# A change to a kernel

A Trainium2 kernel in raw Bass for eight cores. Each change is traced through the code before it is run; then its result is given, and at the end why.

## The inputs

From the reference program:

~~~python
D_MODEL = 1024
BATCH = 8
SEQ = 2048
DEPTH = 1
SSM_WIDTH = D_MODEL // 2
SSM_GROUP = 16
SSM_GROUPS = SSM_WIDTH // SSM_GROUP
SSM_STATE = 64
HEAD_DIM = 64
ATTN_SLOTS = (D_MODEL // 2) // HEAD_DIM
ATTN_PATTERNS = ((128, 1), (512, 4), (2048, 16))
N_PATTERNS = len(ATTN_PATTERNS)
N_Q_HEADS = ATTN_SLOTS * N_PATTERNS
ATTN_WIDTH = ATTN_SLOTS * HEAD_DIM
ROPE_THETA = 500000.0
ROPE_DIM = HEAD_DIM // 4
BAND_BLOCK = 64
N_BRANCHES = 2
EPS = 1e-6
NEG_INF = -1e30
COL_SIZES = (SSM_WIDTH, SSM_WIDTH, N_Q_HEADS * HEAD_DIM, ATTN_WIDTH, ATTN_WIDTH, ATTN_WIDTH, N_BRANCHES * D_MODEL)
IN_WIDTH = int(sum(COL_SIZES))
SPLITS = tuple(int(s) for s in np.cumsum(COL_SIZES)[:-1])
def setup_inputs(seed: int = 0) -> dict:
    key = jax.random.key(seed)
    ks = jax.random.split(key, 20)
    f32 = jnp.float32
    G, P, H = SSM_GROUPS, SSM_STATE, SSM_GROUP
    nrm = lambda k, shape, scale: jax.random.normal(k, shape, f32) * scale
    x = jax.random.normal(ks[0], (BATCH, SEQ, D_MODEL), f32)
    norm_w = 1.0 + nrm(ks[1], (DEPTH, D_MODEL), 0.02)
    w_in = nrm(ks[2], (DEPTH, D_MODEL, IN_WIDTH), D_MODEL ** -0.5)
    b_gate = nrm(ks[3], (DEPTH, N_BRANCHES * D_MODEL), 0.02)
    q_norm_w = 1.0 + nrm(ks[4], (DEPTH, HEAD_DIM), 0.02)
    k_norm_w = 1.0 + nrm(ks[5], (DEPTH, HEAD_DIM), 0.02)
    ssm_lam_re = -0.5 + nrm(ks[6], (DEPTH, 2, G, P), 0.01)
    ssm_lam_im = jnp.pi * jnp.arange(P, dtype=f32)[None, None, None, :] + nrm(ks[7], (DEPTH, 2, G, P), 0.01)
    ssm_log_dt = jax.random.uniform(ks[8], (DEPTH, 2, G), f32, math.log(1e-3), math.log(1e-1))
    ssm_b_re = nrm(ks[9], (DEPTH, 2, G, P, H), (2.0 * H) ** -0.5)
    ssm_b_im = nrm(ks[10], (DEPTH, 2, G, P, H), (2.0 * H) ** -0.5)
    ssm_c_re = nrm(ks[11], (DEPTH, 2, G, H, P), (P / 2.0) ** -0.5)
    ssm_c_im = nrm(ks[12], (DEPTH, 2, G, H, P), (P / 2.0) ** -0.5)
    ssm_d = 1.0 + nrm(ks[13], (DEPTH, SSM_WIDTH), 0.1)
    w_glu = nrm(ks[14], (DEPTH, SSM_WIDTH, 2 * SSM_WIDTH), SSM_WIDTH ** -0.5)
    b_glu = nrm(ks[15], (DEPTH, 2 * SSM_WIDTH), 0.02)
    w_proj_ssm = nrm(ks[16], (DEPTH, SSM_WIDTH, D_MODEL), SSM_WIDTH ** -0.5)
    w_proj_attn = nrm(ks[17], (DEPTH, ATTN_WIDTH, D_MODEL), ATTN_WIDTH ** -0.5)
    w_out = nrm(ks[18], (DEPTH, D_MODEL, D_MODEL), D_MODEL ** -0.5)
    return {"x": x, "norm_w": norm_w, "w_in": w_in, "b_gate": b_gate,
            "q_norm_w": q_norm_w, "k_norm_w": k_norm_w,
            "ssm_lam_re": ssm_lam_re, "ssm_lam_im": ssm_lam_im, "ssm_log_dt": ssm_log_dt,
            "ssm_b_re": ssm_b_re, "ssm_b_im": ssm_b_im, "ssm_c_re": ssm_c_re, "ssm_c_im": ssm_c_im,
            "ssm_d": ssm_d, "w_glu": w_glu, "b_glu": b_glu,
            "w_proj_ssm": w_proj_ssm, "w_proj_attn": w_proj_attn, "w_out": w_out}
~~~

## The kernel

This version passes the check below. Parts that the changes do not touch are left out, as marked.

~~~python
import math
import numpy as np
import ml_dtypes
import concourse.bass as bass
import concourse.mybir as mybir
from concourse.bass_utils import run_bass_kernel_spmd
F32 = mybir.dt.float32
BF16 = mybir.dt.bfloat16
I32 = mybir.dt.int32
AF = mybir.ActivationFunctionType
ALU = mybir.AluOpType
AX = mybir.AxisListType
L = 2048
D = 1024
EPS = 1e-6
NCORES = 8
GELU = AF.Gelu_apprx_tanh
TWO_PI = 2 * math.pi
def host_consts():
    c = {}
    ident = np.eye(128, dtype=np.float32)
    c["c_ident"] = ident.astype(ml_dtypes.bfloat16)
    c["c_jdent"] = np.ascontiguousarray(ident[:, ::-1]).astype(ml_dtypes.bfloat16)
    c["c_identf"] = ident.copy()
    k = np.arange(128)[:, None]
    q = np.arange(256)[None, :]
    band = (np.abs((q - 64) - k) <= 64).astype(np.float32)
    edge = [band[:, 192:256], band[:, 64:192], band[:, 0:64]]
    masks = [band[:, 192:256], band[:, 64:256], band, band, band[:, 0:192], band[:, 0:64]] + edge + edge + [band[:, 64:192]]
    c["c_band"] = np.concatenate(masks, axis=1).astype(ml_dtypes.bfloat16)
    inv = 500000.0 ** (-np.arange(0, 16, 2, dtype=np.float32) / 16.0)
    pos = np.arange(L, dtype=np.float32)
    ang = pos[:, None] * inv[None, :]
    cos = np.cos(ang).astype(np.float32)
    sin = np.sin(ang).astype(np.float32)
    cc = np.concatenate([cos, cos], axis=1).reshape(16, 128, 16).transpose(1, 0, 2)
    ss = np.concatenate([-sin, sin], axis=1).reshape(16, 128, 16).transpose(1, 0, 2)
    c["c_rope"] = np.ascontiguousarray(np.stack([cc, np.concatenate([ss[:, :, 8:], ss[:, :, :8]], axis=2)], axis=2))
    tau = np.zeros((128, 17, 2, 16), np.float32)
    for j in range(9):
        tau[:, j, 0], tau[:, j, 1] = j, 8 - j
    for i in range(8):
        tau[:, 9 + i, 0], tau[:, 9 + i, 1] = 7 - i, i
    c["c_tau"] = tau.reshape(128, 17, 32)
    return c
CONST_SPECS = [("c_ident", [128, 128], BF16), ("c_jdent", [128, 128], BF16), ("c_identf", [128, 128], F32),
               ("c_band", [128, 1664], BF16), ("c_rope", [128, 16, 2, 16], F32),
               ("c_tau", [128, 17, 32], F32)]
IN_SPECS = [("x", [L, D]), ("norm_w", [D]), ("w_in", [D, 6144]), ("b_gate", [2048]), ("q_norm_w", [64]),
            ("k_norm_w", [64]), ("ssm_lam_re", [2, 32, 64]), ("ssm_lam_im", [2, 32, 64]), ("ssm_log_dt", [2, 32]),
            ("ssm_b_re", [2, 32, 64, 16]), ("ssm_b_im", [2, 32, 64, 16]), ("ssm_c_re", [2, 32, 16, 64]),
            ("ssm_c_im", [2, 32, 16, 64]), ("ssm_d", [512]), ("w_glu", [512, 1024]), ("b_glu", [1024]),
            ("w_proj_ssm", [512, 1024]), ("w_proj_attn", [512, 1024]), ("w_out", [D, D])]
def key_tokens(o, j):
    if o == 0:
        return 128 * j, 1
    if o == 1:
        return 512 * (j % 4) + j // 4, 4
    return j, 16
def attention_groups():
    out = [("C", i) for i in range(4)]
    for qb in range(4):
        out += [(kind, qb) for kind in ("A", "B", "E", "F")]
    return out
def score_tiles(kind, i):
    if kind == "C":
        return [(2, r, r, 16, 128, 128 * (r - 4 * i)) for r in range(4 * i, 4 * i + 4)]
    if kind in "AB":
        js = ((4 * i - 1, 0), (4 * i, 64), (4 * i + 1, 256)) if kind == "A" else (
            (4 * i + 2, 0), (4 * i + 3, 256), (4 * i + 4, 448))
        out = []
        for j, col in js:
            lo, hi = max(128 * j - 64, 512 * i), min(128 * j + 192, 512 * i + 512)
            if 0 <= j <= 15:
                out.append((0, j, lo, 1, hi - lo, col))
        return out
    out = []
    for k, r in enumerate((0, 1) if kind == "E" else (2, 3)):
        for j, q0, n, col in ((i - 1, 0, 64, 0), (i, 0, 128, 64), (i + 1, 64, 64, 192)):
            if 0 <= j <= 3:
                out.append((1, 4 * r + j, 4 * (128 * i + q0) + r, 4, n, 256 * k + col))
    return out
def score_cols(kind, i, t):
    if kind in "EF":
        return t.rearrange("p h (k n) -> p h k n", k=2)[:, :, :, 64 if i == 0 else 0:192 if i == 3 else 256]
    if kind == "A":
        return t[:, :, 64 if i == 0 else 0:512]
    if kind == "B":
        return t[:, :, 0:448 if i == 3 else 512]
    return t
GLIST = attention_groups()
NG = 20
NP = 16
def early_ring():
    out = [("u", n) for n in range(16)] + [("ut", n) for n in range(16)]
    for q in range(4):
        out += [("zb", 4 * q + v) for v in range(4)] + [("bex", 4 * q + v) for v in range(4)]
    for n in range(16):
        out += [("sf", n), ("sb", n)]
    return out
def late_ring():
    out = []
    for blk, tbs in ((0, (1, 2)), (1, (0, 3))):
        for gb in range(8):
            out += [("yf", 8 * blk + gb), ("yb", 8 * blk + gb)]
        for i in range(8):
            out.append(("gelu", 8 * blk + i))
        for k in range(2):
            for v in range(4):
                out += [(kind, 8 * blk + 4 * k + v) for kind in ("glu_h1", "glu_sg", "glu_sz")]
    for tb in range(4):
        for n in range(8):
            out += [(kind, 8 * tb + n) for kind in ("mix_m1", "mix_m2", "mix_ga", "mix_gb")]
        out += [("mix_res", 8 * tb + i) for i in range(8)]
    return out
EARLY = early_ring()
LATE = late_ring()
EBANK = {key: m % 8 for m, key in enumerate(EARLY)}
LBANK = {key: m % 8 for m, key in enumerate(LATE)}
GLU_TB = (1, 2, 0, 3)
class Names:
    pass
def build():
    nc = bass.Bass("TRN2", target_bir_lowering=False, dynamic_dma_scratch_size=4096)
    T, A, V, G, Y = nc.tensor, nc.scalar, nc.vector, nc.gpsimd, nc.sync
    dr = {}
    for name, shape in IN_SPECS:
        dr[name] = nc.dram_tensor(name, shape, F32, kind="ExternalInput").ap()
    for name, shape, dt in CONST_SPECS:
        dr[name] = nc.dram_tensor(name, shape, dt, kind="ExternalInput").ap()
    out_d = nc.dram_tensor("out", [L, D], F32, kind="ExternalOutput").ap()
    vtok_d = [nc.dram_tensor("vtok%d" % i, [L, 128], BF16).ap() for i in range(4)]
    szb_d = nc.dram_tensor("szb_d", [4, 128, L], BF16).ap()
    ut_d = nc.dram_tensor("ut_d", [128, 8192], BF16).ap()
    kall_d = nc.dram_tensor("kall_d", [16, 32, 15, 16], BF16).ap()
    wa_d = [nc.dram_tensor("wa_d%d" % i, [128, 8, 5, 128], BF16).ap() for i in range(1, 4)]
    wza_d = nc.dram_tensor("wza_d", [128, 8, 512], BF16).ap()
    wg_d = [nc.dram_tensor("wg_d%d" % i, [128, 8, 512], BF16).ap() for i in range(4)]
    wglu_d = nc.dram_tensor("wglu_d", [128, 4, 1024], BF16).ap()
    wps_d = nc.dram_tensor("wps_d", [128, 4, 1024], BF16).ap()
    wpa_d = nc.dram_tensor("wpa_d", [128, 4, 1024], BF16).ap()
    wo_d = nc.dram_tensor("wo_d", [128, 8, 1024], BF16).ap()
    sems = {}
    def S(name):
        if name not in sems:
            sems[name] = nc.semaphore(name).__enter__()
        return sems[name]
    M = Names()
    psum = nc.psum_tensor("ps", [128, 8, 512], F32).__enter__()
    ps = [psum[:, i, :] for i in range(8)]
    def sb(name, at, shape, dt):
        return nc.alloc_sbuf_tensor_at(name, shape, dt, offset=at)
    at = 4224
    M.ident = sb("s_ident", at, [128, 128], BF16)
    M.jdent = sb("s_jdent", at + 256, [128, 128], BF16)
    M.identf = sb("s_identf", at + 512, [128, 128], F32)
    M.band = sb("s_band", at + 1024, [128, 1664], BF16)
    M.rope = sb("s_rope", at + 4352, [128, 16, 2, 16], F32)
    M.wqkb = sb("wqkb", at + 6400, [128, 8, 64], BF16)
    M.M8 = sb("M8", at + 7424, [128, 32, 2, 2], F32)
    M.zst = sb("zst", at + 7936, [128, 32, 2], F32)
    M.nst = [sb("nst%d" % i, at + 8192 + 128 * i, [128, 4, 8], F32) for i in range(4)]
    M.stat = sb("stat", at + 8704, [128, 16, 4], F32)
    M.bias = sb("bias", at + 8960, [128, 24], F32)
    M.bgate, M.bglu = M.bias[:, 0:16], M.bias[:, 16:24]
    M.eps = sb("eps", at + 9056, [128, 1], F32)
    M.dT = sb("dT", at + 9088, [16, 32], F32)
    XNT, HB_, QK0, QK1, VA0, VA1 = 13440, 46208, 62592, 78976, 95360, 113792
    WA_, TMP, P2_, PT_, RD_, SX_, CA_, SCAN = 132224, 142464, 154752, 162944, 167040, 169088, 202112, 220544
    M.xnT = sb("xnT", XNT, [128, 8, L], BF16)
    M.HB = [sb("HB%d" % i, HB_ + 4096 * i, [128, L], BF16) for i in range(4)]
    M.QKT = [sb("QKT%d" % i, (QK0, QK1)[i], [128, 4, L], BF16) for i in range(2)]
    M.VA = [sb("VA%d" % i, (VA0, VA1)[i], [128, 3, 16, 192], BF16) for i in range(2)]
    M.WA = sb("WA", WA_, [128, 8, 5, 128], BF16)
    M.sq = [sb("sq%d" % i, TMP + 2048 * i, [128, 8, 64], F32) for i in range(2)]
    M.qn = [sb("qn%d" % i, TMP + 4096 + 1024 * i, [128, 8, 64], BF16) for i in range(2)]
    M.qbf = [sb("qbf%d" % i, TMP + 6144 + 1024 * i, [128, 8, 64], BF16) for i in range(4)]
    M.rp = [sb("rp%d" % i, TMP + 10240 + 1024 * i, [128, 2, 8, 16], F32) for i in range(2)]
    M.P2 = sb("PW", P2_, [128, 2, L], BF16)
    M.PT = [sb("PT%d" % i, a, [128, 2, 512], BF16) for i, a in enumerate((PT_, PT_ + 2048, HB_ + 12288, WA_ + 8192))]
    M.rden = sb("rden", RD_, [128, 512], F32)
    M.SX = sb("SX", SX_, [128, 32, 2, 258], BF16)
    M.CAre = sb("CAre", CA_, [128, 32, 9, 16], BF16)
    M.NCAim = sb("NCAim", CA_ + 9216, [128, 32, 9, 16], BF16)
    M.PRD = [sb("PRD%d" % i, SCAN + 512 * i, [128, 32, 2, 2], F32) for i in range(2)]
    M.SUM = [sb("SUM%d" % i, SCAN + 1024 + 256 * i, [128, 32, 2], F32) for i in range(2)]
    M.NEWR = sb("NEWR", SCAN + 1536, [128, 3, 8, 32, 2], F32)
    M.xin = [sb("xin%d" % i, SX_ + 4096 * i, [128, D], F32) for i in range(4)]
    M.xnb = [sb("xnb%d" % i, SX_ + 16384 + 2048 * i, [128, D], BF16) for i in range(3)]
    M.normw = sb("normw", SX_ + 22528, [128, D], F32)
    M.junk = sb("junk", SX_ + 26624, [128, D], BF16)
    M.Braw = sb("Braw", SX_ + 28672, [128, 2, 32, 16], F32)
    M.U = sb("U", SX_, [128, 2, 32, 8, 16], BF16)
    M.wU = sb("wU", QK1, [128, 8, 512], BF16)
    M.wqk = sb("wqk", QK1 + 8192, [128, 2, 64], F32)
    M.brow = sb("brow", QK1 + 8704, [24, 128], F32)
    M.drow = sb("drow", QK1 + 9216, [32, 16], F32)
    M.ldt = sb("ldt", QK1 + 9280, [16, 2, 2], F32)
    M.Bex = sb("Bex", QK1, [128, 32, 2, 128], BF16)
    M.UT = sb("UT", HB_, [128, 32, 256], BF16)
    M.tau = sb("s_tau", HB_, [128, 17, 32], F32)
    M.pex = sb("pw_ex", HB_ + 2176, [128, 17, 32], F32)
    M.pan = sb("pw_an", HB_ + 4352, [128, 2, 17, 32], F32)
    M.pki = sb("pw_ki", HB_ + 8704, [128, 2, 17, 32], I32)
    M.pkf = sb("pw_kf", HB_ + 8704, [128, 2, 17, 32], F32)
    M.LL = sb("LL", HB_ + 13056, [16, 3, 2, 128], F32)
    M.DT = sb("DT", HB_ + 16128, [128, 32], F32)
    M.wzb = sb("wzb", VA1, [128, 8, 512], BF16)
    M.AR = sb("pwr", VA1 + 8192, [128, 17, 32], F32)
    M.AI = sb("pwi", VA1 + 10368, [128, 17, 32], F32)
    M.NAI = sb("pwn", VA1 + 12544, [128, 9, 32], F32)
    M.ZZ = sb("ZZ", VA1 + 13696, [128, 8, 32], F32)
    M.LRI = sb("LRI", VA1 + 14720, [128, 2, 32], F32)
    M.E1 = sb("E1", VA1 + 14976, [128, 2, 32], F32)
    M.szb = [sb("szb%d" % i, VA1 + 15232 + 1024 * i, [128, 512], BF16) for i in range(3)]
    M.BB = sb("BB", P2_, [128, 2, 32, 16], F32)
    M.CC = sb("CC", P2_ + 4096, [128, 2, 2, 4, 128], F32)
    M.BAq = sb("BAq", P2_ + 4096, [128, 2, 8, 8, 16], BF16)
    M.SC = [sb("SC%d" % i, PT_ + 2048 * i, [128, 4, 8, 16], F32) for i in range(2)]
    M.BBb = sb("BBb", RD_, [128, 2, 32, 16], BF16)
    M.SCG = [sb("SCG%d" % i, SCAN + 2304 * i, [128, 4, 9, 16], F32) for i in range(2)]
    M.CT = sb("CT", SCAN + 4608, [128, 2, 32, 16], F32)
    M.Kall = [sb("Kall%d" % i, HB_ + 4096 + 1920 * i, [16, 4, 15, 16], BF16) for i in range(2)]
    M.Dm = sb("Dm", HB_ + 8192, [16, 32, 16], F32)
    M.Ktmp = [sb("Ktmp%d" % i, HB_ + 10240 + 256 * i, [16, 4, 16], F32) for i in range(2)]
    M.UTr = sb("UTr", QK0, [128, 32, 256], BF16)
    M.Wt = sb("Wt", VA0, [128, 32, 128], BF16)
    M.wglu = sb("wglu", VA0 + 8192, [128, 4, 1024], BF16)
    M.wza = sb("wza", WA_, [128, 8, 512], BF16)
    M.wps = sb("wps", TMP, [128, 4, 1024], BF16)
    M.szr = sb("szr", TMP + 8192, [128, L], BF16)
    M.Ysb = sb("Ysb", QK1, [128, 8, 512], BF16)
    M.YB = sb("YB", QK1 + 8192, [128, 8, 512], BF16)
    M.YH = sb("YH", VA1, [128, 4, L], BF16)
    M.YG = [sb("YG%d" % i, P2_ + 4096 * i, [128, 4, 512], BF16) for i in range(2)]
    M.sgt = [sb("sgt%d" % i, a, [128, 512], F32) for i, a in enumerate((VA1 + 16384, VA0 + 16384))]
    M.szt = [sb("szt%d" % i, a, [128, 512], F32) for i, a in enumerate((WA_ + 8192, RD_))]
    M.wg = [sb("wg%d" % i, SX_ + 8192 * i, [128, 8, 512], BF16) for i in range(4)]
    M.wo = sb("wo", CA_, [128, 8, 1024], BF16)
    M.wpa = sb("wpa", QK0, [128, 4, 1024], BF16)
    M.sga = [sb("sga%d" % i, QK0 + 8192 + 2048 * i, [128, 512], F32) for i in range(2)]
    M.sgb = [sb("sgb%d" % i, QK0 + 12288 + 2048 * i, [128, 512], F32) for i in range(2)]
    M.m1 = [sb("m1%d" % i, PT_ + 2048 * i, [128, 512], F32) for i in range(2)]
    M.mixT = [sb("mixT%d" % i, QK1 + 8192 * i, [128, 8, 512], BF16) for i in range(2)]
    M.xres = [sb("xres%d" % i, VA0 + 4096 * i, [128, D], F32) for i in range(2)]
    xnT, ident, identf = M.xnT, M.ident, M.identf
    VN = [M.VA[i][:].rearrange("p o j (h x) -> p o h j x", h=3)[:, :, 0:3:2] for i in range(2)]
    def mm(out, lhsT, rhs, start, stop):
        return T.matmul(out, lhsT, rhs, start=start, stop=stop, skip_group_check=True)
    def probs(hp, g):
        kind, i = GLIST[g]
        if kind == "C":
            return M.P2[:, :, 512 * i:512 * (i + 1)]
        k = (16 * hp + g - 4) % 3
        return M.PT[3 if k == 2 and hp == 3 else k][:]
    def chans(t, gb):
        c0 = 128 * (gb // 2)
        return t[:, :, c0:c0 + 128].rearrange("p t (g c h) -> p g t c h", g=4, c=2)[:, :, :, gb % 2, :]
    def freed(ring, m):
        kind = ring[m][0]
        return S(kind), sum(key[0] == kind for key in ring[:m + 1])
    def sync_program():
        def load_x(i):
            if i >= 4:
                Y.wait_ge(S("x_nb"), i - 3)
            Y.dma_start(out=M.xin[i % 4][:], in_=dr["x"][128 * i:128 * (i + 1), :]).then_inc(S("d_x%d" % (i % 4)), 16)
        load_x(0)
        Y.dma_start(out=M.normw[:], in_=dr["norm_w"].unsqueeze(0).broadcast_to([128, D])).then_inc(S("d_normw"), 16)
        for i in range(1, 4):
            load_x(i)
        Y.dma_start(out=M.tau[:], in_=dr["c_tau"]).then_inc(S("d_tau"), 16)
        for blk, nm in enumerate(("q_norm_w", "k_norm_w")):
            Y.dma_start(out=M.wqk[:, blk, :], in_=dr[nm].unsqueeze(0).broadcast_to([128, 64])).then_inc(S("d_wqk"), 16)
        Y.dma_start(out=M.rope[:], in_=dr["c_rope"]).then_inc(S("d_rope"), 16)
        for i in range(4, 6):
            load_x(i)
        for ri, nm in enumerate(("ssm_b_re", "ssm_b_im")):
            for d in range(2):
                Y.dma_start(out=M.Braw[:, ri, 16 * d:16 * d + 16, :],
                            in_=dr[nm][d].rearrange("(a b) p h -> (b p) a h", b=2)).then_inc(S("d_braw"), 16)
        for i in range(6, 9):
            load_x(i)
        for ri, nm in enumerate(("ssm_c_re", "ssm_c_im")):
            for d in range(2):
                for half in range(2):
                    Y.dma_start(out=M.CC[:, ri, d, :, 64 * half:64 * half + 64],
                                in_=dr[nm][d].rearrange("(gq g8) h p -> (g8 h) gq p", gq=4)).then_inc(S("d_cc"), 16)
        load_x(9)
        for nm, t in (("c_band", M.band), ("c_jdent", M.jdent)):
            Y.dma_start(out=t[:], in_=dr[nm]).then_inc(S("d_band"), 16)
# ... lines 291 to 309 left out
        def load_WA(hp):
            Y.wait_ge(S("pq"), 16 * hp)
            Y.wait_ge(S("v_mm"), 4 * hp)
            Y.wait_ge(S("c_wa%d" % hp), 80)
            Y.dma_start(out=M.WA[:], in_=wa_d[hp - 1]).then_inc(S("d_waq"), 16)
        v_orders(0)
        load_WA(1)
        for q in range(16):
            Y.wait_ge(S("zb"), q + 1)
            Y.dma_start(out=szb_d[q % 4, :, 512 * (q // 4):512 * (q // 4) + 512], in_=M.szb[q % 3][:]).then_inc(S("d_szb%d" % (q % 3)), 16)
        Y.wait_ge(S("ut"), 16)
# ... lines 321 to 373 left out
    def gpsimd_program():
        def w_in_cols(dst, c0, n, sem):
            G.dma_start(out=dst, in_=dr["w_in"][:, c0:c0 + n].rearrange("(kt p) n -> p kt n", p=128)).then_inc(S(sem), 16)
        def store_WA(hp):
            for blk, c0 in enumerate((1024, 1536, 2048, 2560, 3072)):
                w_in_cols(wa_d[hp - 1][:, :, blk, :], c0 + 128 * hp, 128, "c_wa%d" % hp)
        def rows(dst, name, sem):
            G.dma_start(out=dst, in_=dr[name].rearrange("(kt p) n -> p kt n", p=128)).then_inc(S(sem), 16)
        def load_WA(hp):
            for blk, c0 in enumerate((1024, 1536, 2048, 2560, 3072)):
                w_in_cols(M.WA[:, :, blk, :], c0 + 128 * hp, 128, "d_wa")
        def gt(out, in0, in1, op):
            return G.tensor_tensor(out=out, in0=in0, in1=in1, op=op)
        def gs(out, in0, s1, op0, s2=None, op1=None):
            if op1 is None:
                return G.tensor_scalar(out=out, in0=in0, scalar1=s1, scalar2=None, op0=op0)
            return G.tensor_scalar(out=out, in0=in0, scalar1=s1, scalar2=s2, op0=op0, op1=op1)
        pre = [0]
        def step(ins):
            ins.then_inc(S("gpre"), 1)
            pre[0] += 1
        def after():
            G.wait_ge(S("gpre"), pre[0])
# ... lines 397 to 431 left out
        ZZ, LRI = M.ZZ, M.LRI
# ... lines 433 to 462 left out
        gt(M.BB[:, 1], M.BB[:, 1], tmp2, ALU.add).then_inc(S("bb"), 1)
        G.wait_ge(S("bb"), 2)
        step(G.tensor_copy(out=M.BBb[:], in_=M.BB[:]))
        step(gs(M.NAI[:], M.AI[:, 0:9], -1.0, ALU.mult))
        for lo, hi, j in ((0, 16, 8), (16, 32, 0)):
            step(G.tensor_copy(out=M.M8[:, lo:hi, 0, 0:1], in_=M.AR[:, j, lo:hi].unsqueeze(2)))
            step(G.tensor_copy(out=M.M8[:, lo:hi, 1, 1:2], in_=M.AR[:, j, lo:hi].unsqueeze(2)))
            step(gs(M.M8[:, lo:hi, 0, 1:2], M.AI[:, j, lo:hi].unsqueeze(2), -1.0, ALU.mult))
            step(G.tensor_copy(out=M.M8[:, lo:hi, 1, 0:1], in_=M.AI[:, j, lo:hi].unsqueeze(2)))
        w_in_cols(M.wzb[:], 3584, 512, "d_wzb")
        G.wait_ge(S("ct"), 8)
        after()
        T1, T2 = M.SCG[0][:], M.SCG[1][:]
        for q in range(8):
            gsl = slice(4 * q, 4 * q + 4)
            cre = M.CT[:, 0, gsl, :].unsqueeze(2).broadcast_to([128, 4, 9, 16])
            cim = M.CT[:, 1, gsl, :].unsqueeze(2).broadcast_to([128, 4, 9, 16])
            ar = M.AR[:, 0:9, gsl].rearrange("p j g -> p g j").unsqueeze(3).broadcast_to([128, 4, 9, 16])
            ai = M.AI[:, 0:9, gsl].rearrange("p j g -> p g j").unsqueeze(3).broadcast_to([128, 4, 9, 16])
            nai = M.NAI[:, :, gsl].rearrange("p j g -> p g j").unsqueeze(3).broadcast_to([128, 4, 9, 16])
            step(gt(T1, cre, ar, ALU.mult))
            step(gt(T2, cim, ai, ALU.mult))
            after()
            step(gt(M.CAre[:, gsl], T1, T2, ALU.subtract))
            after()
            step(gt(T1, cre, nai, ALU.mult))
            step(gt(T2, cim, ar, ALU.mult))
            after()
            step(gt(M.NCAim[:, gsl], T1, T2, ALU.subtract))
            after()
            if q in (0, 2, 4):
                store_WA(1 + q // 2)
        G.memset(M.PRD[0][:], 0.0).then_inc(S("gca"), 1)
        G.wait_ge(S("sx0"), 1)
        G.wait_ge(S("sf"), 16)
        G.wait_ge(S("sb"), 16)
        G.wait_ge(S("zst"), 1)
        G.wait_ge(S("gca"), 1)
        prev = M.zst[:]
        for k in range(256):
            if k == 20:
                w_in_cols(wza_d, 512, 512, "c_wza")
            if k == 40:
                rows(wglu_d, "w_glu", "c_wglu")
            if k == 60:
                rows(wps_d, "w_proj_ssm", "c_wps")
            if k == 80:
                rows(wpa_d, "w_proj_attn", "c_wpa")
            if k in (100, 120, 140, 160):
                i = (k - 100) // 20
                w_in_cols(wg_d[i], (4096, 5120, 4608, 5632)[i], 512, "c_wg%d" % i)
            if k == 180:
                rows(wo_d, "w_out", "c_wo")
            b, i = divmod(k, 8)
            prd, tot, new = M.PRD[k % 2], M.SUM[k % 2], M.NEWR[:, b % 3, i]
            if k:
                G.wait_ge(S("scan_x"), k)
            gt(prd[:], M.M8[:], prev.unsqueeze(2).broadcast_to([128, 32, 2, 2]), ALU.mult).then_inc(S("scan_p"), 1)
            G.wait_ge(S("scan_p"), k + 1)
            gt(tot[:], prd[:, :, :, 0], M.SX[:, :, :, 2 + k], ALU.add).then_inc(S("scan_t"), 1)
            G.wait_ge(S("scan_t"), k + 1)
            if i == 0 and b >= 3:
                G.wait_ge(S("conv"), b - 2)
            gt(new, tot[:], prd[:, :, :, 1], ALU.add).then_inc(S("scan_x"), 1)
            prev = new
            if i == 7:
                G.wait_ge(S("scan_x"), k + 1)
                G.tensor_copy(out=M.SX[:, :, :, 2 + 8 * b:10 + 8 * b],
                              in_=M.NEWR[:, b % 3].rearrange("p s g r -> p g r s")).then_inc(S("conv"), 1)
        G.wait_ge(S("c_wo"), 16)
    def tensor_program():
        def x_tile(i):
            T.wait_ge(S("x_nb"), i + 1)
            if i >= 2:
                T.wait_ge(S("x_evA"), i - 1)
                T.wait_ge(S("x_evV"), i - 1)
            for half in range(2):
                pt = ps[4 + 2 * (i % 2) + half]
                for j in range(4):
                    kt = half * 4 + j
                    ins = mm(pt[:, j * 128:(j + 1) * 128], M.xnb[i % 3][:, kt * 128:(kt + 1) * 128], ident[:], True, True)
                ins.then_inc(S("x_tr"), 1)
        def proj(hp, i):
            n = 16 * hp + i
            if i == 0:
                T.wait_ge(S("d_waq"), 16 * hp) if hp else T.wait_ge(S("d_wa"), 80)
            if n >= 2:
                T.wait_ge(S("qn"), n - 1)
            for kt in range(8):
                ins = mm(ps[n % 2][:], xnT[:, kt, 128 * i:128 * (i + 1)], M.WA[:, kt, 0:4, :], kt == 0, kt == 7)
            ins.then_inc(S("pq"), 1)
        def values(hp, i):
            n = 16 * hp + i
            if i % 4 == 0 and n >= 4:
                T.wait_ge(S("v_ev"), n // 4)
            if i == 0:
                T.wait_ge(S("d_waq"), 16 * hp) if hp else T.wait_ge(S("d_wa"), 80)
            for kt in range(8):
                ins = mm(ps[2][:, 128 * (i % 4):128 * (i % 4) + 128], xnT[:, kt, 128 * i:128 * (i + 1)],
                         M.WA[:, kt, 4, :], kt == 0, kt == 7)
            if i % 4 == 3:
                ins.then_inc(S("v_mm"), 1)
        def turn(n):
            T.wait_ge(S("rope"), n + 1)
            if n:
                T.wait_ge(S("qkt"), n)
            for blk in range(4):
                ins = mm(ps[3][:, blk * 128:(blk + 1) * 128],
                         M.qbf[n % 4][:, 2 * blk:2 * blk + 2, :].rearrange("p b d -> p (b d)"), ident[:], True, True)
            ins.then_inc(S("tr"), 1)
        T.wait_ge(S("d_idf"), 16)
        T.wait_ge(S("d_ll"), 32)
        T.wait_ge(S("dt_exp"), 1)
        for ri in range(3):
            for d in range(2):
                c0 = 32 * ri + 16 * d
                ins = T.transpose(ps[0][:, c0:c0 + 16], M.LL[:, ri, d, :], identf[0:16, 0:16])
        ins.then_inc(S("ll_tr"), 1)
        T.wait_ge(S("d_bias"), 48)
        T.transpose(ps[1][:, 0:24], M.brow[:], identf[0:24, 0:24])
        T.transpose(ps[1][0:16, 32:64], M.drow[:], identf[0:32, 0:32]).then_inc(S("bias_tr"), 1)
        T.wait_ge(S("d_id"), 16)
        x_tile(0)
        T.wait_ge(S("lri"), 1)
        T.wait_ge(S("dt"), 1)
        T.wait_ge(S("bias"), 1)
        for i in range(1, 19):
            if i < 16:
                x_tile(i)
            if i - 1 < 16:
                T.wait_ge(S("x_evA"), i)
                T.wait_ge(S("x_evV"), i)
                proj(0, i - 1)
                values(0, i - 1)
            if i >= 3:
                turn(i - 3)
            if i == 17:
                T.wait_ge(S("d_cc"), 128)
                for ri in range(2):
                    for d in range(2):
                        for gq in range(4):
                            ins = T.transpose(ps[4 + 2 * ri + d][:, 128 * gq:128 * gq + 128], M.CC[:, ri, d, gq, :], identf[:])
                        ins.then_inc(S("cc_tr"), 1)
        T.wait_ge(S("d_wu"), 16)
        T.wait_ge(S("qn"), 16)
        T.wait_ge(S("v_ev"), 4)
        T.wait_ge(S("qkt"), 16)
        for m, (kind, n) in enumerate(EARLY):
            pt = ps[m % 8]
            if m >= 8:
                T.wait_ge(*freed(EARLY, m - 8))
            elif m == 4:
                T.wait_ge(S("ct"), 8)
            if kind == "u":
                c0 = 1024 * (n // 8) + n % 8
                for kt in range(8):
                    ins = mm(pt[:], xnT[:, kt, c0:c0 + 1017:8], M.wU[:, kt, :], kt == 0, kt == 7)
                ins.then_inc(S("u_mm"), 1)
            elif kind == "ut":
                if n == 0:
                    T.wait_ge(S("u"), 16)
                for k in range(4):
                    g, ct = 2 * n + k // 2, k % 2
                    ins = mm(pt[:, k * 128:(k + 1) * 128], M.U[:, ct, g].rearrange("p s h -> p (s h)"), ident[:], True, True)
                ins.then_inc(S("ut_mm"), 1)
            elif kind == "zb":
                if n == 0:
                    T.wait_ge(S("d_wzb"), 16)
                tb, v = n // 4, n % 4
                for kt in range(8):
                    ins = mm(pt[:], M.wzb[:, kt, v * 128:(v + 1) * 128], xnT[:, kt, 512 * tb:512 * (tb + 1)], kt == 0, kt == 7)
                ins.then_inc(S("zb_mm"), 1)
            elif kind == "bex":
                q, g2 = n // 4, 2 * (n % 4)
                if n % 4 == 0:
                    T.wait_ge(S("ba"), 2 * (q + 1))
                for k in range(4):
                    ins = mm(pt[:, k * 128:(k + 1) * 128], M.BAq[:, k % 2, g2 + k // 2].rearrange("p s h -> p (s h)"),
                             ident[:], True, True)
                ins.then_inc(S("ba_tr"), 1)
            else:
                d = 0 if kind == "sf" else 1
                if n == 0 and d == 0:
                    T.wait_ge(S("bex"), 16)
                    T.wait_ge(S("ut"), 16)
                for ri in range(2):
                    for gp in range(2):
                        ins = mm(pt[64 * gp:64 * gp + 64, ri * 256:(ri + 1) * 256],
                                 M.Bex[:, 16 * d + n, ri, 64 * gp:64 * gp + 64], M.UT[:, 2 * n + gp, :], True, True)
                ins.then_inc(S("s_mm"), 1)
        T.wait_ge(S("sf"), 16)
        T.wait_ge(S("sb"), 16)
        T.wait_ge(S("gca"), 1)
        T.wait_ge(S("d_band"), 32)
        def scores(hp, g):
            kind, i = GLIST[g]
            if 20 * hp + g:
                T.wait_ge(S("exp"), 20 * hp + g)
            qk = M.QKT[hp % 2]
            for o, j, q0, qstep, n, col in score_tiles(kind, i):
                st, stp = key_tokens(o, j)
                for hh in range(2):
                    ins = mm(ps[4 + hh][:, col:col + n], qk[64 * hh:64 * hh + 64, 3, st:st + 127 * stp + 1:stp],
                             qk[64 * hh:64 * hh + 64, o, q0:q0 + (n - 1) * qstep + 1:qstep], True, True)
            ins.then_inc(S("s_full"), 1)
        def products(hp, g):
            kind, qb = GLIST[g]
            va = M.VA[hp % 2]
            T.wait_ge(S("mask"), 20 * hp + g + 1)
            if kind == "A":
                if 4 * hp + qb:
                    T.wait_ge(S("fin"), 2 * (4 * hp + qb))
                if qb == 0:
                    T.wait_ge(S("d_vin"), 256 * (hp + 1))
            for hh in range(2):
                acc = ps[6 + hh]
                if kind == "A":
                    for r in range(16):
                        mm(acc[:, r:r + 497:16], va[:, 2, r, 64 * hh:64 * hh + 128],
                           M.P2[:, hh, 128 * r + 32 * qb:128 * r + 32 * qb + 32], r == 0, False)
                tiles = score_tiles(kind, qb)
                for gi, (o, j, q0, qstep, n, col) in enumerate(tiles):
                    a0 = q0 - 512 * qb
                    ins = mm(acc[:, a0:a0 + (n - 1) * qstep + 1:qstep], va[:, o, j, 64 * hh:64 * hh + 128],
                             probs(hp, g)[:, hh, col:col + n], False, kind == "F" and gi == len(tiles) - 1)
            ins.then_inc(S("pv"), 1)
        def k_group(u):
            if u >= 2:
                T.wait_ge(S("kall"), u - 1)
            rows = slice(64 * (u % 2), 64 * (u % 2) + 64)
            for gl in range(4):
                g2 = 4 * (u // 2) + gl
                for d in range(2):
                    o_ = ps[6 + u % 2][32 * d:32 * d + 16, gl * 128:(gl + 1) * 128]
                    for k, ca in enumerate((M.CAre, M.NCAim)):
                        ins = mm(o_, M.BBb[rows, k, 16 * d + g2, :],
                                 ca[rows, 16 * d + g2, d:d + 8, :].rearrange("p j h -> p (j h)"), k == 0, k == 1)
            ins.then_inc(S("k_mm"), 1)
        for hp in range(4):
            for t in range(NG + 1):
                if t < NG:
                    scores(hp, t)
                if hp < 3:
                    if t < 4:
                        for i in range(4 * t, 4 * t + 4):
                            values(hp + 1, i)
                    if t < 16:
                        proj(hp + 1, t)
                    if 2 <= t < 18:
                        turn(16 * (hp + 1) + t - 2)
                if hp == 0 and t < 4:
                    k_group(2 * t)
                    k_group(2 * t + 1)
                if hp == 0 and t == 6:
                    T.wait_ge(S("kall"), 8)
                if t >= 1 and GLIST[t - 1][0] == "B":
                    products(hp, t - 2)
                if t >= 1 and GLIST[t - 1][0] in "BEF":
                    products(hp, t - 1)
        T.wait_ge(S("fin"), 32)
        T.wait_ge(S("qkt"), 64)
        T.wait_ge(S("d_utr"), 16)
        T.wait_ge(S("d_wt"), 128)
        for m, (kind, n) in enumerate(LATE):
            pt = ps[m % 8]
            if m >= 8:
                T.wait_ge(*freed(LATE, m - 8))
            if kind in ("yf", "yb"):
                blk, gb = n // 8, n % 8
                if kind == "yf" and gb == 0:
                    T.wait_ge(S("conv"), 24 if blk == 0 else 32)
                gp = gb % 2
                rows = slice(64 * gp, 64 * gp + 64)
                for gl in range(4):
                    g2 = 4 * (gb // 2) + gl
                    o_ = pt[:, gl * 128:(gl + 1) * 128]
                    segs = [(0, 128, 64)] if blk == 0 else [(0, 64, 0), (64, 128, 192)]
                    d = 0 if kind == "yf" else 1
                    for lo, hi, c0 in segs:
                        if d == 0:
                            mm(o_[lo:hi], M.UTr[:, 2 * g2 + gp, c0:c0 + hi - lo], M.Wt[:, 2 * g2 + gp, :], True, False)
                        for k, ca in enumerate((M.CAre, M.NCAim)):
                            ins = mm(o_[lo:hi], M.SX[rows, 16 * d + g2, k, c0 + 1:c0 + 1 + hi - lo],
                                     ca[rows, 16 * d + g2, 1 - d:9 - d, :].rearrange("p j h -> p (j h)"),
                                     d == 1 and k == 0, k == 1)
                if kind == "yb":
                    ins.then_inc(S("y_mm"), 1)
                else:
                    ins.then_inc(S("yf_mm"), 1)
            elif kind == "gelu":
                blk, k, cht = n // 8, (n % 8) // 4, n % 4
                if n % 8 == 0:
                    T.wait_ge(S("yf"), 8 * (blk + 1))
                    T.wait_ge(S("yb"), 8 * (blk + 1))
                for t in range(8):
                    chs = slice(cht * 128, (cht + 1) * 128)
                    mm(pt[:, t:t + 505:8], M.Ysb[:, t, chs], ident[:, 64 * k:64 * k + 64], True, False)
                    ins = mm(pt[:, t:t + 505:8], M.YB[:, t, chs], M.jdent[:, 64 * k:64 * k + 64], False, True)
                ins.then_inc(S("yt_mm"), 1)
            elif kind in ("glu_h1", "glu_sg", "glu_sz"):
                k, v = n // 4, n % 4
                tsl = slice(512 * GLU_TB[k], 512 * GLU_TB[k] + 512)
                if n == 0 and kind == "glu_h1":
                    T.wait_ge(S("d_wglu"), 16)
                    T.wait_ge(S("d_wza"), 16)
                if v == 0 and kind == "glu_h1":
                    T.wait_ge(S("gelu"), 4 * (k + 1))
                if kind == "glu_sz":
                    for kt in range(8):
                        ins = mm(pt[:], M.wza[:, kt, v * 128:(v + 1) * 128], xnT[:, kt, tsl], kt == 0, kt == 7)
                else:
                    c0 = (0 if kind == "glu_h1" else 512) + 128 * v
                    for kt in range(4):
                        ins = mm(pt[:], M.wglu[:, kt, c0:c0 + 128], M.YG[k % 2][:, kt, :], kt == 0, kt == 3)
                ins.then_inc(S("glu_mm"), 1)
            elif kind == "mix_res":
                tb, il, half = n // 8, (n % 8) // 2, n % 2
                if n % 8 == 0:
                    T.wait_ge(S("mix_sum"), 8 * (tb + 1))
                    T.wait_ge(S("d_wo"), 16)
                for k in range(8):
                    ins = mm(pt[:], M.mixT[tb % 2][:, k, il * 128:(il + 1) * 128],
                             M.wo[:, k, half * 512:(half + 1) * 512], k == 0, k == 7)
                ins.then_inc(S("res_mm"), 1)
            else:
                tb, k = n // 8, n % 8
                tsl, nsl = slice(512 * tb, 512 * tb + 512), slice(128 * k, 128 * k + 128)
                if kind == "mix_m1":
                    if n == 0:
                        T.wait_ge(S("d_wps"), 16)
                    if k == 0:
                        T.wait_ge(S("glu_hat"), 4 * (GLU_TB.index(tb) + 1))
                    for kt in range(4):
                        ins = mm(pt[:], M.wps[:, kt, nsl], M.YH[:, kt, tsl], kt == 0, kt == 3)
                elif kind == "mix_m2":
                    if n == 0:
                        T.wait_ge(S("d_wpa"), 16)
                        T.wait_ge(S("hbz"), 4)
                    for kt in range(4):
                        ins = mm(pt[:], M.wpa[:, kt, nsl], M.HB[kt][:, tsl], kt == 0, kt == 3)
                else:
                    wi = (0 if kind == "mix_ga" else 2) + k // 4
                    if tb == 0 and k % 4 == 0:
                        T.wait_ge(S("d_wg%d" % wi), 16)
                    for kt in range(8):
                        c0 = 128 * (k % 4)
                        ins = mm(pt[:], M.wg[wi][:, kt, c0:c0 + 128], xnT[:, kt, tsl], kt == 0, kt == 7)
                ins.then_inc(S("mix_mm"), 1)
    def scalar_program():
        def x_square(i):
            A.wait_ge(S("d_x%d" % (i % 4)), 16 * (i // 4 + 1))
            if i:
                A.wait_ge(S("x_sq"), i)
            A.activation(out=M.junk[:], in_=M.xin[i % 4][:], func=AF.Square, accum_out=M.stat[:, i, 0:1]).then_inc(S("x_sq"), 1)
            A.wait_ge(S("x_sq"), i + 1)
            A.activation(out=M.stat[:, i, 1:2], in_=M.stat[:, i, 0:1], func=AF.Ln, scale=1.0 / D,
                         bias=M.eps[:]).then_inc(S("x_ln"), 1)
            A.wait_ge(S("x_ln"), i + 1)
            A.activation(out=M.stat[:, i, 3:4], in_=M.stat[:, i, 1:2], func=AF.Exp, scale=-0.5).then_inc(S("x_rstd"), 1)
        def x_evac(i):
            A.wait_ge(S("x_tr"), 2 * i + 1)
            A.activation(out=xnT[:, 0:4, 128 * i:128 * (i + 1)], in_=ps[4 + 2 * (i % 2)][:].rearrange("p (a n) -> p a n", a=4),
                         func=AF.Copy).then_inc(S("x_evA"), 1)
        def square(n):
            A.wait_ge(S("pq"), n + 1)
            if n >= 2:
                A.wait_ge(S("nst_red"), n - 1)
            A.activation(out=M.sq[n % 2][:], in_=ps[n % 2][:].rearrange("p (b d) -> p b d", b=8),
                         func=AF.Square).then_inc(S("sq"), 1)
        def rstd(n):
            A.wait_ge(S("nst_red"), n + 1)
            A.activation(out=M.nst[n % 4][:, 1, :], in_=M.nst[n % 4][:, 0, :], func=AF.Ln, scale=1.0 / 64,
                         bias=M.eps[:]).then_inc(S("nst_ln"), 1)
            A.wait_ge(S("nst_ln"), n + 1)
            if n >= 4:
                A.wait_ge(S("qn"), n - 3)
            A.activation(out=M.nst[n % 4][:, 3, :], in_=M.nst[n % 4][:, 1, :], func=AF.Exp, scale=-0.5).then_inc(S("nst_rs"), 1)
        def qk_evac(n):
            hp, i = divmod(n, 16)
            A.wait_ge(S("tr"), n + 1)
            A.activation(out=M.QKT[hp % 2][:, :, 128 * i:128 * (i + 1)], in_=ps[3][:].rearrange("p (b n) -> p b n", b=4),
                         func=AF.Copy).then_inc(S("qkt"), 1)
        def v_evac(n):
            hp, q = divmod(n, 4)
            A.wait_ge(S("v_mm"), n + 1)
            if q == 0 and hp < 2:
                A.wait_ge(S("va_two" if hp else "va_one"), 1)
            A.activation(out=VN[hp % 2][:, 0, :, 4 * q:4 * q + 4, :].rearrange("p h j d -> p j h d"),
                         in_=ps[2][:].rearrange("p (j h d) -> p j h d", j=4, h=2), func=AF.Copy).then_inc(S("v_ev"), 1)
# ... lines 852 to 899 left out
        for m, (kind, n) in enumerate(EARLY):
# ... lines 901 to 905 left out
            elif kind == "ut":
# ... lines 907 to 910 left out
                A.activation(out=M.UT[:, 2 * n:2 * n + 2, :].rearrange("p g c -> p (g c)"), in_=pt[:],
                             func=AF.Copy).then_inc(S("ut"), 1)
            elif kind == "zb":
                A.wait_ge(S("zb_mm"), n + 1)
                if n >= 3:
                    A.wait_ge(S("d_szb%d" % (n % 3)), 16 * (n // 3))
                A.activation(out=M.szb[n % 3][:], in_=pt[:], func=AF.Silu).then_inc(S("zb"), 1)
            elif kind == "bex":
                A.wait_ge(S("ba_tr"), n + 1)
                A.activation(out=M.Bex[:, 2 * n:2 * n + 2].rearrange("p g r q -> p (g r q)"), in_=pt[:],
                             func=AF.Copy).then_inc(S("bex"), 1)
            elif kind == "sf":
                A.wait_ge(S("s_mm"), 2 * n + 1)
# ... lines 924 to 930 left out
        def denominators(a):
            hp, qb = divmod(a, 4)
            A.wait_ge(S("pv"), 16 * hp + 4 * qb + 4)
            if a:
                A.wait_ge(S("fin"), 2 * a)
            else:
                A.wait_ge(S("k_mm"), 8)
            A.activation(out=M.rden[0:64, :], in_=ps[6][64:128, :], func=AF.Ln).then_inc(S("lden"), 1)
            A.activation(out=M.rden[64:128, :], in_=ps[7][0:64, :], func=AF.Ln).then_inc(S("lden"), 1)
            A.wait_ge(S("lden"), 2 * a + 2)
            A.activation(out=M.rden[:], in_=M.rden[:], func=AF.Exp, scale=-1.0).then_inc(S("rden"), 1)
# ... lines 942 to 1009 left out
        def tt(out, in0, in1, op):
            return V.tensor_tensor(out=out, in0=in0, in1=in1, op=op)
        def x_norm(i):
            V.wait_ge(S("x_rstd"), i + 1)
            if i >= 3:
                V.wait_ge(S("x_tr"), 2 * (i - 2))
            V.scalar_tensor_tensor(out=M.xnb[i % 3][:], in0=M.xin[i % 4][:], scalar=M.stat[:, i, 3:4],
                                   in1=M.normw[:], op0=ALU.mult, op1=ALU.mult).then_inc(S("x_nb"), 1)
        def x_evac(i):
            V.wait_ge(S("x_tr"), 2 * i + 2)
            V.tensor_copy(out=xnT[:, 4:8, 128 * i:128 * (i + 1)],
                          in_=ps[5 + 2 * (i % 2)][:].rearrange("p (a n) -> p a n", a=4)).then_inc(S("x_evV"), 1)
        def mean_square(n):
            V.wait_ge(S("sq"), n + 1)
            if n >= 4:
                V.wait_ge(S("nst_ln"), n - 3)
            V.tensor_reduce(out=M.nst[n % 4][:, 0, :], in_=M.sq[n % 2][:], op=ALU.add, axis=AX.X).then_inc(S("nst_red"), 1)
# ... lines 1027 to 1203 left out
_CACHE = {}
# ... lines 1205 to 1227 left out
~~~

## The check

Each version is built for the chip and then run in the instruction-level simulator with its race detector on. The run must end, and the outputs must be finite and agree with the reference within bounds. A version can fail by a data race, a semaphore race, a deadlock, NaN or inf, wrong values, a read of memory that it has not written, or a refusal by the build. The simulator fills memory that was never written with NaN and refuses most reads of bytes that still belong to an earlier tile.

## Change 1, to the kernel above

~~~diff
--- before.py
+++ after.py
@@ -93,10 +93,10 @@
 NP = 16
 def early_ring():
     out = [("u", n) for n in range(16)] + [("ut", n) for n in range(16)]
-    for q in range(4):
-        out += [("zb", 4 * q + v) for v in range(4)] + [("bex", 4 * q + v) for v in range(4)]
+    out += [("bex", n) for n in range(16)]
     for n in range(16):
         out += [("sf", n), ("sb", n)]
+    out += [("zb", n) for n in range(16)]
     return out
 def late_ring():
     out = []
~~~

### Trace

1. Hunk one, only hunk: `early_ring()` drops the four interleaved rounds of four `zb` and four `bex`. It emits `bex` 0..15 after `ut`, then the `sf`/`sb` pairs, then `zb` 0..15 last. Touched: `EARLY`, `EBANK` (m % 8), all eight PSUM banks, semaphores `zb`, `bex`, `sf`, `sb`, `ba_tr`, `s_mm`, `zb_mm`, and buffers `Bex`, `BAq`, `SX`, `wzb`, `szb`.

2. Positions. u is m = 0..15, ut 16..31, bex 32..47, sf/sb 48..79, zb 80..95. The total stays 96. Before, bex and zb shared 32..63 and sf/sb were 64..95, so the last eight entries were sf/sb 12..15. Now the last eight are zb 8..15, and since 88 % 8 = 0, zb 8 sits in bank 0, zb 10 in bank 2, zb 12 in bank 4 and zb 13 in bank 5.

3. Do the waits inside the ring still fit? `T.wait_ge(*freed(EARLY, m - 8))` counts keys of the same kind up to m - 8. At m = 40 (bex 8) the wait is bex ≥ 1; at m = 48 (sf 0) it is bex ≥ 9; at m = 80 (zb 0) entry 72 is sf 12, so sf ≥ 13; at m = 95 entry 87 is zb 7, so zb ≥ 8. Each kind is numbered in ascending order, so these counts match the bank's previous user. Reuse within the ring closes.

4. Do the data inputs arrive? `sf` 0 waits `bex` ≥ 16 and `ut` ≥ 16, both produced earlier in the ring. `bex` n % 4 == 0 waits `ba` ≥ 2(q + 1). The maker of `BAq` lies in lines left out, so its place in that engine's order cannot be checked. `zb` 0 waits `d_wzb`, which GpSimd issues before its CA loop with no dependence on the ring. `Bex` covers `wU` at QK1; its first write follows `ba_tr`, which the in-order matmul completion places after all u matmuls.

5. Can the zb stores lock up? ScalarE at zb n ≥ 3 waits `d_szb%d` ≥ 16(n // 3): zb 3 needs the store of 0, zb 15 needs five stores on slot 0. SyncE reaches those stores after `v_orders(0)` (partly left out) and `load_WA(1)`, whose printed waits are `pq` 16, `v_mm` 4 and `c_wa1` 80. GpSimd issues those five copies at q = 0 of the CA loop, before it waits for `sf` or `sb`. No cycle appears in the printed lines. The later `ut` wait on SyncE is already met.

6. What guards the banks when the ring ends? After the loop TensorE executes:
`T.wait_ge(S("sf"), 16)`, `T.wait_ge(S("sb"), 16)`, `T.wait_ge(S("gca"), 1)`, `T.wait_ge(S("d_band"), 32)`.
In the old order the first two covered the evacuation of all eight banks. Now they concern entries 48..79. The strongest zb wait TensorE has made is zb ≥ 8 at m = 95, so the reads of zb 8..15 are not covered.

7. Does another of these waits imply zb? `gca` comes from `G.memset(M.PRD[0][:], 0.0)`, after the CA loop; the printed GpSimd waits from `bb` onward are `bb`, `ct` and `gpre`, none of them tied to a late zb. `d_band` is a constants load issued on SyncE long before the szb stores. Neither orders the ScalarE read `A.activation(out=M.szb[n % 3][:], in_=pt[:], func=AF.Silu)`.

8. First attention trip: `scores(0, 0)` is kind C, and `20 * hp + g` is 0, so no `exp` wait. It writes `ps[4 + hh]`, banks 4 and 5, where zb 12 and 13 await Silu. Then `values(1, 0)` writes `ps[2]` (zb 10); its waits are `v_ev` ≥ 4, already met, and `d_waq` ≥ 16. `proj(1, 0)` writes `ps[0]` (zb 8) after `qn` ≥ 15, also old. `d_waq` comes from `load_WA(1)`, issued before the first szb store, so it implies no zb either.

9. Could ScalarE finish first by luck? zb needs its store slots back through DMA, so it trails the matmuls: zb 12 waits for the store of zb 9. TensorE has no such wait. The Trainium skill's PSUM page says a TensorE write and a ScalarE read in one bank and quadrant must be kept apart by semaphore, and the hardware does not arbitrate.

10. Weighing: the unordered overwrite of banks 4 and 5 while zb 12 and 13 are unread is missing its edge on every schedule. Wrong `szb` values would follow from the same fault, but the race detector meets the access first. A hang through the unseen producers of `BAq` or `va_two` remains possible but unsupported. The forecast is a data race on PSUM at the first attention scores.

Verdict before the run: it fails with a data race (chance of passing: 4 in 100).

### Result

The version failed with a data race.

~~~text
PsumBankConflict: PSUM bank conflict (core 0): PE WRITE(ps) and the earlier Activation READ(ps) both use PSUM bank 4, partitions 0-31, and nothing orders them: the earlier instruction is Activation instruction #230 and engine PE is only synchronized with Activation instructions through #225.
Prior Instruction I-9408 : ACT Activation out=[dt.bfloat16@szb0_125_set:[[512, 128], [1, 512]]] in=[dt.float32@ps_set+2048:[[4096, 128], [1, 512]], 0, 1, 0] func=ActivationFunctionType.Silu  update:S[zb]++1
Current Instruction I-3552 :  PE Matmult out=[dt.float32@ps_set+2048:[[4096, 128], [1, 128]]] in=[dt.bfloat16@QKT0_64_set+4096:[[8192, 64], [16, 128]], dt.bfloat16@QKT0_64_set+6144:[[8192, 64], [16, 128]]] start_tensor_calc=True stop_tensor_calc=True tile_size=(64, 128) tile_position=(0, 0) 
~~~

## Trying a fix

Step 6 found it: PE is synchronized through Activation #225, zb 7; #230 is zb 12, read in bank 4 when `scores(0, 0)` writes there. One `zb` ≥ 16 wait after the ring covers zb 8 to 15, hence all eight banks.

~~~diff
--- before.py
+++ after.py
@@ -653,4 +653,5 @@
         T.wait_ge(S("sf"), 16)
         T.wait_ge(S("sb"), 16)
+        T.wait_ge(S("zb"), 16)
         T.wait_ge(S("gca"), 1)
         T.wait_ge(S("d_band"), 32)
~~~

All sixteen Silu reads now precede the first attention matmul on any bank. ScalarE reaches `zb` 16 through the szb stores, whose printed waits need only pair 0 products and `c_wa1`, so no cycle shows. The run already passed `bex`, `sf` and `sb`. What remains is the unseen producer of `va_two`: it overwrites VA1, which holds `wzb` and `szb`, and may have leaned on the old order. It likely waits for the stores, so a pass is expected. Chance of passing: 86 in 100.

The patched version passed the check.

The pass confirms that the missing edge was the fault; the patched version was not run on a chip. The patch cures it and keeps the new order. It gives up the overlap of the first scores with the reads of zb 14 and 15: a count of 14 would serve there, with 16 before `k_group(0)`. The forecast's "need only" omits `Y.wait_ge(S("zb"), q + 1)` and `v_orders(0)`, partly left out. What it says of `va_two`'s producer is a guess.

## Why change 1 failed

In this rotating ring the bank-reuse wait for a bank's reader comes only when the bank is reused, eight entries later, so where a bank is written again after the loop, that write must be ordered behind the reader of the bank's last entry, by a wait there or by one that implies it. This follows from the `freed(EARLY, m - 8)` wait. Before the change sf/sb 12..15 ended the ring, and the `sf` and `sb` waits covered every bank. A chip is exposed too, whenever the write overlaps the read or comes before it; not run.

The trace in hindsight. The forecast was right. Steps 6 and 8 decided it. Step 4 on `BAq` and step 5 on `v_orders` rested partly on left-out lines. The patched version keeps the new order and passes, which settles both doubts, and the hang left open in step 10, for the simulator.

To carry over. When a change alters which entries end a rotating PSUM ring, check that the next write to each bank after the loop is ordered behind that bank's last reader, by a wait there or by one that implies it, since reuse waits inside the ring never reach the last entry of each bank.
